# A change to a kernel

A Trainium2 kernel in raw Bass. Each change is traced through the code before it is run; then its result is given, and at the end why.

## The inputs

From the reference program:

~~~python
D_MODEL = 1024
BATCH = 1
SEQ = 1024
DEPTH = 1
DEC_BATCH = 8
DEC_SEQ = 1
PAST_LEN = 4096
PAGE_SIZE = 128
N_HEADS = 8
HEAD_DIM = 64
ATT_DIM = N_HEADS * HEAD_DIM
CONV_DIM = D_MODEL - ATT_DIM
CONV_GROUPS = 8
CONV_WIDTH = 3
Q_BLOCK = 128
EPS = 1e-6
SB_BIAS_INIT = -8.0
PROJ_WIDTHS = (CONV_DIM, CONV_DIM, CONV_DIM, CONV_DIM, ATT_DIM, ATT_DIM, ATT_DIM, ATT_DIM)
PROJ_DIM = 4 * CONV_DIM + 4 * ATT_DIM
kernel_name = "hymba_shortconv_stickbreaking_decode_step"
_drawn_inputs = setup_inputs
def setup_inputs(seed: int = 0) -> dict:
    key = jax.random.key(seed)
    ks = jax.random.split(key, 20)
    n_pages = PAST_LEN // PAGE_SIZE
    n_used = DEC_BATCH * n_pages
    n_pool = n_used + max(1, n_used // 4)
    f32 = jnp.float32
    D = D_MODEL
    page_table = jax.random.permutation(ks[0], n_pool)[:n_used].reshape(DEC_BATCH, n_pages).astype(jnp.int32)
    return {
        "x_prompt": jax.random.normal(ks[1], (BATCH, SEQ, D), f32),
        "x_sample": jax.random.normal(ks[2], (DEC_BATCH, DEC_SEQ, D), f32),
        "c_prompt": jax.random.normal(ks[3], (BATCH, D), f32),
        "c_sample": jax.random.normal(ks[4], (DEC_BATCH, D), f32),
        "cache_k": jax.random.normal(ks[5], (DEPTH, n_pool, PAGE_SIZE, N_HEADS, HEAD_DIM), f32),
        "cache_v": jax.random.normal(ks[6], (DEPTH, n_pool, PAGE_SIZE, N_HEADS, HEAD_DIM), f32),
        "state_conv": jax.random.normal(ks[7], (DEPTH, DEC_BATCH, CONV_WIDTH - 1, CONV_DIM), f32),
        "page_table": page_table,
        "w_ada": jax.random.normal(ks[8], (DEPTH, D, 3 * D), f32) * (0.5 * D ** -0.5),
        "b_ada": jax.random.normal(ks[9], (DEPTH, 3 * D), f32) * 0.02,
        "g_pre": 1.0 + 0.01 * jax.random.normal(ks[10], (DEPTH, D), f32),
        "w_in": jax.random.normal(ks[11], (DEPTH, D, PROJ_DIM), f32) * D ** -0.5,
        "conv_w": jax.random.normal(ks[12], (DEPTH, CONV_WIDTH, CONV_DIM), f32) * CONV_WIDTH ** -0.5,
        "g_conv": 1.0 + 0.01 * jax.random.normal(ks[13], (DEPTH, CONV_DIM), f32),
        "b_sb": SB_BIAS_INIT + 0.1 * jax.random.normal(ks[17], (DEPTH, N_HEADS), f32),
        "g_attn": 1.0 + 0.01 * jax.random.normal(ks[14], (DEPTH, ATT_DIM), f32),
        "w_out": jax.random.normal(ks[15], (DEPTH, CONV_DIM + ATT_DIM, D), f32) * (CONV_DIM + ATT_DIM) ** -0.5,
        "g_post": 1.0 + 0.01 * jax.random.normal(ks[16], (DEPTH, D), f32),
    }
def setup_inputs(seed=0):
    import zlib
    import numpy as np
    out = dict(_drawn_inputs(seed))
    spreads = {}
    factors = {'g_pre': 4.568, 'g_conv': 8.0, 'b_sb': 7.991, 'g_attn': 8.0, 'g_post': 8.0}
    for name, (base, spread) in spreads.items():
        noise = np.random.default_rng([zlib.crc32(name.encode()), seed]).standard_normal(out[name].shape)
        drawn = base * np.exp(spread * noise) if base else spread * noise
        out[name] = __import__('jax').numpy.asarray(drawn.astype(out[name].dtype))
    for name, factor in factors.items():
        out[name] = (out[name] * factor).astype(out[name].dtype)
    return out
~~~

## The kernel

This version passes the check below. Parts that the changes do not touch are left out, as marked.

~~~python
from contextlib import ExitStack
import concourse.bass as bass
from concourse import mybir
F32 = mybir.dt.float32
BF16 = mybir.dt.bfloat16
F32R = mybir.dt.float32r
I32 = mybir.dt.int32
ALU = mybir.AluOpType
ACT = mybir.ActivationFunctionType
AX_X = mybir.AxisListType.X
P = 128
D = 1024
KT = D // P
SEQ = 1024
TT = SEQ // P
NB = 8
NT = SEQ + NB
NTP = SEQ + 32
CH = NT // 3
HALF = 512
GROUPS = HALF // P
HD = 64
NH = 8
QC = 512
# ... lines 25 to 28 left out
CLAMP = 40.0
HIDE = -2.0 ** 100
ADA_AT = (6, 14)
OUT_UNITS = 2 * TT
# ... lines 33 to 39 left out
Q_, K_, V_, GC_, GA_, HC_, CC_, BC_ = range(8)
PART = [4, 5, 6, 3, 7, 0, 2, 1]
# ... lines 42 to 55 stand in the diff
            return parity, slots.index(slot)
    return 0, None
def stick_breaking_mixer(nc, x_prompt, x_sample, c_prompt, c_sample, cache_k, cache_v, state_conv,
# ... lines 59 to 62 left out
    with ctx:
        ctx.enter_context(nc.allow_non_contiguous_dma(reason="per-channel rows of 512 bytes"))
        def sb(name, shape, dt=F32):
            return ctx.enter_context(nc.sbuf_tensor(name, shape, dt))
        def sem(name):
            return ctx.enter_context(nc.semaphore(name))
        hT = sb("hT", [P, KT, NTP])
        xy = sb("xy", [P, TT, D])
        ring = sb("ring", [P, 8192])
        wsl = sb("wsl", [P, 2, KT, P])
        qT = sb("qT", [P, SEQ])
        kT = sb("kT", [P, NT])
        vN = sb("vN", [P, TT, P])
# ... lines 76 to 80 left out
        tmp = sb("tmp", [P, NT])
        oT = sb("oT", [P, SEQ])
# ... lines 83 to 94 stand in the diff
        zd = sb("zd", [P, 2, NH, PAGES])
        zb = sb("zb", [P, NH * PAGES])
        zx = sb("zx", [P, NH * PAGES])
        tsc = zx
        spd = sb("spd", [P, NH * PAGES])
        tsh = sb("tsh", [P, NH, PAGES])
        keep = sb("keep", [P, NH, PAGES])
        apad = sb("apad", [P, NH, PAGES])
# ... lines 103 to 106 left out
        ident = sb("ident", [P, P])
        e32 = sb("e32", [P, 32])
        ntri = sb("ntri", [P, P], F32R)
        nones = sb("nones", [P, P], F32R)
        unseen = sb("unseen", [P, P], BF16)
        ident_b = sb("ident_b", [P, P], BF16)
        ones = sb("ones", [P, P])
        par = sb("par", [P, NPAR])
        bsb = sb("bsb", [P, NH])
# ... lines 116 to 119 left out
        mods = sb("mods", [P, 2 * KT, 9])
# ... lines 121 to 125 left out
        ada_slot = [ring[:, 4096 * i:4096 * (i + 1)].rearrange("p (k c) -> p k c", k=KT) for i in range(2)]
        yT = xy
        kN = oT[:, :].rearrange("p (t c) -> p t c", t=TT)
        qsel = om
# ... lines 130 to 136 stand in the diff
        w_full = [sem(f"w_full{i}") for i in range(2)]
        k_full = [sem(f"k_full{i}") for i in range(4)]
        v_full = [sem(f"v_full{i}") for i in range(4)]; v_used = sem("v_used")
        pool_const = sem("pool_const"); dve_const = sem("dve_const")
# ... lines 141 to 150 left out
        step_dve = sem("step_dve")
        pj_full = sem("pj_full"); pj_free = sem("pj_free")
# ... lines 153 to 162 stand in the diff
        d_zx = sem("d_zx"); d_exp = sem("d_exp"); d_ln = sem("d_ln"); d_sp = sem("d_sp")
        d_t = sem("d_t"); d_a = sem("d_a")
# ... lines 165 to 170 left out
        wo_full = [sem(f"wo_full{k}") for k in range(KT)]; xr_full = [sem(f"xr_full{i}") for i in range(4)]
# ... lines 172 to 217 left out
        def _(sp_e):
# ... lines 219 to 244 left out
            sp_e.dma_start(bsb[:, :], bcast(b_sb, NH)).then_inc(small_in, 16)
# ... lines 246 to 258 left out
            def pair_numbers(seq, r):
                _, numbers = nc.values_load_multi_w_load_instructions(
# ... lines 261 to 280 left out
            def body(g, first, last):
                for t in range(SLOTS):
# ... lines 283 to 291 left out
                    if t == 12:
                        sp_e.wait_ge(pj_free, PJ * g + 8)
                        sp_e.dma_start(v_prompt.rearrange("a b (t p) (g h) d -> g (a b) p t (h d)", p=P, g=GROUPS)[
                            bass.ds(g, 1)].rearrange("a b p t c -> (a b p) t c"), vN[:, :, :]).then_inc(vout, 16)
                    if t == 13:
                        sp_e.wait_ge(ms_free, MS * g + M_KN1 + 1)
                        sp_e.dma_start(k_prompt.rearrange("a b (t p) (g h) d -> g (a b) p t (h d)", p=P, g=GROUPS)[
                            bass.ds(g, 1)].rearrange("a b p t c -> (a b p) t c"), kN[:, :, :]).then_inc(kout, 16)
# ... lines 300 to 302 left out
            def last_values(rrs):
                for rr in rrs:
# ... lines 305 to 311 stand in the diff
            last_values(range(4))
            sp_e.wait_ge(pj_full, PJ * GROUPS)
# ... lines 314 to 317 left out
            def load_residual(t):
                dst = kring[:, t % 4].rearrange("p j c -> p (j c)")
                if t < TT:
# ... lines 321 to 331 left out
            for t in range(TT):
# ... lines 333 to 337 left out
                else:
                    sp_e.dma_start(y_v[t][:, 0:HALF], yo(t)[:, 0:HALF]).then_inc(y_out[t % 2], 16)
                    sp_e.wait_ge(y_ready, TT + 1)
# ... lines 341 to 355 left out
        def _(pool):
            pool.memset(ident[:, :], 0.0).then_inc(pool_const, 1)
            pool.memset(tri, -1.0).then_inc(pool_const, 1)
            pool.memset(half[:, :], -0.5).then_inc(pool_const, 1)
            pool.memset(unseen[:, :], HIDE).then_inc(pool_const, 1)
            pool.memset(ident_b[:, :], 0.0).then_inc(pool_const, 1)
# ... lines 362 to 368 left out
            pool.affine_select(out=ident_b[:, :], in_=ident_b[:, :], compare_op=ALU.not_equal, fill=1.0, base=0,
                               pattern=[[-1, P]], channel_multiplier=1).then_inc(pool_const, 1)
            pool.wait_ge(var_ready, 2)
            pool.tensor_tensor(rs[:, 0:TT], ss[:, 0:TT], half[:, 0:TT], ALU.pow).then_inc(rstd_ready, 1)
            pool.tensor_tensor(rs[0:NB, TT:TT + 1], ss[0:NB, TT:TT + 1], half[0:NB, 0:1], ALU.pow).then_inc(rstd_ready, 1)
            def body(g, first, last):
                for t in range(SLOTS):
# ... lines 376 to 378 left out
                    if not (first and t < 2):
                        pool.wait_ge(red_done, 32 * g + t - 1)
# ... lines 381 to 391 stand in the diff
            for t in range(TT):
                if t == TT - 2:
                    pool.wait_ge(ss_var, 2)
                    pool.tensor_tensor(rs[0:NB, 16:18], ss[0:NB, 16:18], half[0:NB, 0:2], ALU.pow).then_inc(ss_rstd, 1)
                if t == TT - 1:
# ... lines 397 to 402 left out
        def _(act):
            def run(out, in_, func, done, **kw):
                nc.scalar.activation(out, in_, func, **kw).then_inc(done, 1)
# ... lines 406 to 420 left out
            act.wait_ge(ssq, TT)
# ... lines 422 to 441 left out
            def evac(g, first, last, m):
                act.wait_ge(pj_full, PJ * g + m + 1)
                if m % 3 == 2 and 2 <= m <= 17:
                    load_w(g, m // 3 + 2)
                if m in (20, 23) and not last:
                    load_w(g + 1, m // 3 - 6)
                src = ps[:, PJB + m % 2, :]
                if m < 3:
                    n = CH if m < 2 else SEQ - 2 * CH
                    cols = slice(CH * m, CH * m + n)
                    run(qT[:, cols], src[:, 0:n], ACT.Copy, pj_free, scale=HD ** -0.5)
                elif m < 6:
                    run(kT[:, CH * (m - 3):CH * (m - 2)], src[:, 0:CH], ACT.Copy, pj_free)
                elif m < 8:
                    if m == 6 and not first:
                        act.wait_ge(vout, 16 * g)
                    run(vN[:, 4 * (m - 6):4 * (m - 5), :], src.rearrange("p (t c) -> p t c", t=4), ACT.Copy, pj_free)
                elif m == 8:
                    run(vS[:, bass.ds(g * P, P)], src[0:NB, 0:P], ACT.Copy, pj_free)
                else:
                    s, c = (m - 9) // 3, (m - 9) % 3
                    buf, off = ((gcb, 0), (gab, 0), (hcb, 0), (ub, 2), (bcb, 0))[s]
                    if m == 9 and not first:
                        act.wait_ge(group_done, g)
                    run(buf[:, off + CH * c:off + CH * (c + 1)], src[:, 0:CH], ACT.Copy, pj_free)
            def silu_step(g, k, step):
# ... lines 468 to 475 left out
                else:
                    act.wait_ge(s_exp, 2 * g + k + 1)
                    run(tmp[:, :], tmp[:, :], ACT.Ln, s_ln, bias=1.0)
            def silu_end(g, k):
                act.wait_ge(s_min, 2 * g + k + 1)
                run(tmp[:, :], tmp[:, :], ACT.Exp, s_sig)
            def decode_ln(g, k):
                act.wait_ge(d_zx, 2 * g + k + 1)
                run(zx[:, :], zx[:, :], ACT.Exp, d_exp)
                act.wait_ge(d_exp, 2 * g + k + 1)
                run(zx[:, :], zx[:, :], ACT.Ln, d_ln, bias=1.0)
            def decode_a(g, k, first):
                act.wait_ge(d_t, 2 * g + k + 1)
# ... lines 489 to 519 stand in the diff
                            evac(g, first, last, 8)
                    elif t < SLOTS and u % 2 == 1:
                        evac(g, first, last, 9 + u // 2)
# ... lines 523 to 528 left out
                    if t in (18, 24):
                        silu_end(g, int(t == 24))
                    if t == 17:
# ... lines 532 to 539 stand in the diff
                act.wait_ge(ob_ready, g + 1)
                run(tmp[:, 0:SEQ], oT[:, :], ACT.Square, sq_done)
                act.wait_ge(bconv_ready, g + 1)
                run(gab[:, 0:SEQ], hcb[:, 0:SEQ], ACT.Square, sq_done)
            run_groups(act, body, last_differs=True)
            act.wait_ge(ss_rstd, 1)
            for n in range(OUT_UNITS):
                t, j = divmod(n, 2)
                half_cols = slice(HALF * j, HALF * (j + 1))
                if n == LAST_PV + 1:
                    act.wait_ge(e_w, 1)
                    run(tmp[:, 0:64], tmp[:, 64:128], ACT.Square, e_exp)
# ... lines 552 to 566 left out
                if n == SAMPLE_AT + 1:
                    act.wait_ge(s_mix, 1)
                    run(sB, sA, ACT.Square, s_sq, scale=1.0 / 32.0, accum_out=ss[0:NB, 28:29])
        @block.vector
        def _(v):
            links = [0]
            def link(ins, base=None):
                links[0] += 1
                ins.then_inc(step_dve, 1)
                v.wait_ge(step_dve, links[0] if base is None else base + links[0])
            v.memset(ones[:, :], 1.0).then_inc(dve_const, 1)
            v.memset(minus1, -1.0).then_inc(dve_const, 1)
            v.memset(cT, 0.0).then_inc(dve_const, 1)
            v.memset(hT[:, :, SEQ:NTP], 0.0).then_inc(dve_const, 1)
            v.memset(ub[:, 0:2], 0.0).then_inc(dve_const, 1)
# ... lines 582 to 595 stand in the diff
            v.tensor_tensor(cwk, cnat, cwk, ALU.mult).then_inc(c_silu, 1)
            v.wait_ge(cT_full, 1)
            v.tensor_copy(cT[:, :, 0:9], ps[:, MB, 0:9 * KT].rearrange("p (k c) -> p k c", k=KT)).then_inc(cT_copied, 1)
            v.wait_ge(par_full, 1)
            v.tensor_copy(par[:, :], ps[:, DB, 0:NPAR]).then_inc(par_copied, 1)
            v.tensor_copy(stT[:, :, :, :], ps[:, DB, 64:64 + 64].rearrange("p (g b w) -> p g b w", g=GROUPS, b=NB))\
                .then_inc(par_copied, 1)
            v.wait_ge(ssq, TT + 1)
            v.tensor_scalar(ss[:, 0:TT], ss[:, 0:TT], 1.0 / D, EPS, ALU.mult, ALU.add).then_inc(var_ready, 1)
            v.tensor_scalar(ss[0:NB, TT:TT + 1], ss[0:NB, TT:TT + 1], 1.0 / D, EPS, ALU.mult, ALU.add)\
                .then_inc(var_ready, 1)
            v.wait_ge(rstd_ready, 2)
            for t in range(TT):
                v.tensor_scalar(xy[:, t, :], xy[:, t, :], rs[:, t:t + 1], None, ALU.mult).then_inc(x_scaled, 1)
            v.tensor_scalar(xs, xs, rs[0:NB, TT:TT + 1], None, ALU.mult).then_inc(x_scaled, 1)
# ... lines 611 to 613 left out
            v.wait_ge(xT_full, 2 * KT + 1)
# ... lines 615 to 617 left out
            mps = ps[:, MB, 256:256 + 9 * 2 * KT].rearrange("p (k c) -> p k c", c=9)
            link(v.tensor_tensor(mods[:, :, :], mps, par[:, R_BA:R_BA + 16].unsqueeze(2).to_broadcast([P, 16, 9]), ALU.add))
            link(v.tensor_scalar(mods[:, KT:, :], mods[:, KT:, :], 1.0, None, ALU.add))
            link(v.tensor_tensor(mods[:, KT:, :], mods[:, KT:, :],
                                 par[:, R_GP:R_GP + 8].unsqueeze(2).to_broadcast([P, KT, 9]), ALU.mult))
            v.wait_ge(xT_act, KT)
            v.wait_ge(xT_sdve, 1)
            link(v.tensor_tensor(hT[:, :, SEQ:NT], hT[:, :, SEQ:NT], mods[:, KT:, 1:9], ALU.mult))
            v.tensor_tensor(hT[:, :, SEQ:NT], hT[:, :, SEQ:NT], mods[:, 0:KT, 1:9], ALU.add).then_inc(h_ready, 1)
            for c in range(3):
                cols = slice(CH * c, min(CH * (c + 1), SEQ))
# ... lines 629 to 634 stand in the diff
                gs = 3 * n
                if n == 0:
                    v.wait_ge(gate_in, 32)
                v.wait_ge(gate_ps, 2 * n + 1)
                v.tensor_tensor(gps[:, cols], ps[0:NB, DB, :], bb[0:NB, cols], ALU.add).then_inc(gate_step, 1)
                v.wait_ge(gate_step, gs + 1)
                v.tensor_tensor(gps[:, cols], gps[:, cols], gp[0:NB, cols], ALU.mult).then_inc(gate_step, 1)
                v.wait_ge(gate_step, gs + 2)
                v.wait_ge(gate_ps, 2 * n + 2)
                v.tensor_tensor(bb[:, cols], ps[:, DB, :], bb[:, cols], ALU.add).then_inc(gate_step, 1)
                v.wait_ge(gate_step, gs + 3)
                v.tensor_tensor(gp[:, cols], gp[:, cols], bb[:, cols], ALU.mult)
# ... lines 647 to 654 left out
            def seq_q_copy(g, k):
                v.wait_ge(ms_full, MS * g + (M_QB1 if k else M_QB0) + 1)
                v.tensor_copy(qb[:, k, :], ps[:, MB, :]).then_inc(ms_free, 1)
            def body(g, first, last):
# ... lines 659 to 662 left out
                def decode_scores(k):
                    lk(v.tensor_tensor(zb[:, :].rearrange("p (h r) -> p h r", h=NH), zd[:, k],
                                       bsb[:, :].unsqueeze(2).to_broadcast([P, NH, PAGES]), ALU.add))
                    v.tensor_scalar(zx[:, :], zb[:, :], CLAMP, None, ALU.min).then_inc(d_zx, 1)
# ... lines 667 to 669 left out
                def decode_log_weights(k):
# ... lines 671 to 675 left out
                    ins = v.tensor_tensor(zb[:, :], ps[:, MB, 0:256], zb[:, :], ALU.add)
                    ins.then_inc(ms_free, 1)
                    v.wait_ge(ms_free, MS * g + (M_CUM1 if k else M_CUM0) + 1)
                    v.tensor_tensor(zb[:, :], zb[:, :], tsc[:, :], ALU.add).then_inc(d_t, 1)
                def own_heads(parity):
                    seq = 2 * g - parity
                    v.wait_ge(v_used, NQUAD * (seq + 1))
                    v.tensor_tensor(om[:, :].rearrange("p (h d) -> p h d", h=NH),
                                    ps[:, DB, :].rearrange("p (h d) -> p h d", h=NH),
                                    e32[:, 0:NH].unsqueeze(2).to_broadcast([P, NH, HD]), ALU.mult).then_inc(d_om, 1)
                def own_heads_copy(parity):
                    seq = 2 * g - parity
                    v.wait_ge(d_oT, seq + 1)
                    v.tensor_copy(osT[:, :, bass.ds(seq, 1)], ps[:, DB, 0:GROUPS].unsqueeze(2)).then_inc(d_free, 1)
                seq_q(g, 0)
                seq_q_copy(g, 0)
                for t in range(SLOTS):
                    u = t - 8
# ... lines 694 to 726 stand in the diff
                        v.wait_ge(ms_full, MS * g + M_KN0 + t - 8 + 1)
                        v.tensor_copy(kN[:, 4 * (t - 8):4 * (t - 7), :],
                                      ps[:, MB, :].rearrange("p (t c) -> p t c", t=4)).then_inc(ms_free, 1)
                    if t == 10:
                        v.wait_ge(ms_full, MS * g + M_KNS + 1)
                        v.tensor_copy(kS[:, bass.ds(g * P, P)], ps[0:NB, MB, 0:P]).then_inc(ms_free, 1)
# ... lines 733 to 742 left out
                    if t == 17:
                        if not first:
                            own_heads_copy(1)
# ... lines 746 to 751 stand in the diff
                v.wait_ge(pj_free, PJ * g + 21)
                lk(v.tensor_tensor(ub[:, 2:2 + NT], ub[:, 2:2 + NT], hcb[:, :], ALU.mult))
                decode_softplus(1)
                tap = lambda w: par[:, bass.ds(R_CW + 4 * w + g, 1)]
                lk(v.tensor_scalar(hcb[:, 0:SEQ], ub[:, 2:2 + SEQ], tap(2), None, ALU.mult))
                lk(v.scalar_tensor_tensor(hcb[:, 0:SEQ], ub[:, 1:1 + SEQ], tap(1), hcb[:, 0:SEQ], ALU.mult, ALU.add))
                lk(v.scalar_tensor_tensor(hcb[:, 0:SEQ], ub[:, 0:SEQ], tap(0), hcb[:, 0:SEQ], ALU.mult, ALU.add))
# ... lines 759 to 762 left out
                v.scalar_tensor_tensor(yT[:, bass.ds(GROUPS + g, 1), :].rearrange("p a s -> p (a s)"), oT[:, :],
                                       par[:, bass.ds(R_GA + g, 1)], gab[:, 0:SEQ], ALU.mult, ALU.mult)
# ... lines 765 to 772 left out
                v.scalar_tensor_tensor(yT[:, bass.ds(g, 1), :].rearrange("p a s -> p (a s)"), hcb[:, 0:SEQ],
                                       par[:, bass.ds(R_GC + g, 1)], gcb[:, 0:SEQ], ALU.mult, ALU.mult)
                v.wait_ge(sq_done, 2 * g + 1)
                v.tensor_tensor(ssb[:, :], ssb[:, :], tmp[:, 0:SEQ], ALU.add)
                v.wait_ge(sq_done, 2 * g + 2)
                v.tensor_tensor(ssa[:, :], ssa[:, :], gab[:, 0:SEQ], ALU.add).then_inc(group_done, 1)
                v.wait_ge(group_done, g + 1)
                assert links[0] == LINKS, links
            def reduce_pair(g, t):
                v.wait_ge(prod_ready, 32 * g + t + 1)
                r = 2 * (t % 16)
# ... lines 784 to 806 stand in the diff
            def silu_mul(g, x, k):
                v.wait_ge(s_sig, 2 * g + int(k) + 1)
                v.tensor_tensor(x[:, :], x[:, :], tmp[:, :], ALU.mult).then_inc(silu_done, 1)
            def out_copy(g, c):
                v.wait_ge(pv_done, NU * g + (8 if c == 0 else NU))
                if c == 0:
                    v.wait_ge(kout, 16 * (g + 1))
                v.tensor_copy(oT[:, QC * c:QC * (c + 1)], ps[:, OB, :]).then_inc(o_free if c == 0 else ob_ready, 1)
# ... lines 815 to 822 left out
            v.tensor_scalar(ss[:, 0:16], ps[:, MB, 0:16], 1.0 / HALF, EPS, ALU.mult, ALU.add).then_inc(ss_var, 1)
            def last_sequence():
                v.wait_ge(v_used, NQUAD * NB)
                v.tensor_tensor(om[:, :].rearrange("p (h d) -> p h d", h=NH), ps[:, DB, :].rearrange("p (h d) -> p h d", h=NH),
                                e32[:, 0:NH].unsqueeze(2).to_broadcast([P, NH, HD]), ALU.mult).then_inc(d_om, 1)
            def decode_rows():
                v.wait_ge(d_oT, NB)
                v.tensor_copy(osT[:, :, NB - 1:NB], ps[:, DB, 0:GROUPS].unsqueeze(2)).then_inc(d_free, 1)
# ... lines 831 to 847 left out
                v.tensor_copy(qb[0:2, 0, :], ps[0:2, MB, :]).then_inc(conv_sb, 1)
# ... lines 849 to 852 left out
            def sample_mix():
# ... lines 854 to 856 left out
                v.scalar_tensor_tensor(sA, sB, rs[0:NB, 17:18], sA, ALU.mult, ALU.add).then_inc(s_mix, 1)
            def sample_var():
                v.wait_ge(s_sq, 1)
                v.tensor_scalar(ss[0:NB, 22:23], ss[0:NB, 28:29], EPS, None, ALU.add).then_inc(s_var, 1)
            def sample_out():
                v.wait_ge(s_rstd, 1)
                lk(v.scalar_tensor_tensor(sA, sA, rs[0:NB, 22:23], gps, ALU.mult, ALU.mult))
                v.wait_ge(xr_full[TT % 4], 16 * (TT // 4 + 1))
                v.tensor_tensor(sA, sA, kring[0:NB, TT % 4].rearrange("p j c -> p (j c)"), ALU.add).then_inc(ys_ready, 1)
            v.wait_ge(ss_rstd, 1)
            for n in range(OUT_UNITS):
# ... lines 868 to 880 left out
                v.scalar_tensor_tensor(mm_(t)[:, half_cols], ps[:, 2 * (n % 3) + 1, :], rs[:, 8 + t:9 + t],
                                       ma(t)[:, half_cols], ALU.mult, ALU.add).then_inc(m_ready, 1)
# ... lines 883 to 889 left out
                v.scalar_tensor_tensor(ss[:, 20 + t % 2:21 + t % 2], ss[:, sq:sq + 1], EPS, ss[:, sq + 1:sq + 2],
                                       ALU.add, ALU.add).then_inc(m_var, 1)
# ... lines 892 to 895 left out
                for cols in ([slice(0, D)] if t < TT - 1 else [slice(0, HALF), slice(HALF, D)]):
# ... lines 897 to 899 left out
                    v.tensor_tensor(yo(t)[:, cols], yo(t)[:, cols], residual[:, cols], ALU.add).then_inc(y_ready, 1)
        @block.tensor
        def _(pe):
            def mm(out, l, r, start, stop):
                return nc.tensor.matmul(out, l, r, start=start, stop=stop, skip_group_check=True)
            pe.wait_ge(pool_const, POOL_CONSTS)
            pe.wait_ge(c_silu, 1)
            for k in range(KT):
                last = nc.tensor.transpose(ps[:, MB, 9 * k:9 * k + 9], cwk[:, P * k:P * (k + 1)], ident[0:9, 0:9])
            last.then_inc(cT_full, 1)
            pe.wait_ge(small_in, 16 * N_SMALL)
            nc.tensor.transpose(ps[:, DB, 0:NPAR], parN, ident[0:NPAR, 0:NPAR])
# ... lines 912 to 918 stand in the diff
                for k in range(KT):
                    j = k % 4
                    last = mm(ps[32 * j:32 * j + 32, bank, :], lhs(k), ada_slot[n % 2][:, k, :], k < 4, k >= 4)
                return last
            def ada(n):
                if n >= 2:
                    pe.wait_ge(ada_copied, n - 1)
                strips(PJB + n % 2, lambda k: cT[:, k, :], n).then_inc(ada_ps, 1)
            ada(0)
            ada(1)
            pe.wait_ge(x_scaled, TT + 1)
            for n in range(2 * KT):
# ... lines 931 to 949 left out
            strips(DB, lambda k: hT[:, k, SEQ:NTP], 4).then_inc(qs_ps, 1)
            pe.wait_ge(ada_copied, 4)
            def gate_strips(n):
# ... lines 953 to 956 left out
                strips(DB, lambda k: cT[:, k, :], 5 + 2 * n).then_inc(ada_ps, 1)
            def gate_sums(n):
                pe.wait_ge(ada_copied, 5 + n)
                mm(ps[0:NB, DB, :], e32[:, 1:9], ada_cols(2048 + HALF * n, HALF), True, True).then_inc(gate_ps, 1)
# ... lines 961 to 963 left out
            def body(g, first, last_):
                def project(m, part, chunk, ks=range(KT)):
                    if first and part == Q_:
                        pe.wait_ge(h_ready, 1 + KT * (chunk + 1))
                    if ks[0] == 0:
                        if chunk == 0:
                            pe.wait_ge(w_full[part % 2], 16 * (4 * g + part // 2 + 1))
                        if not (first and m < 2):
                            pe.wait_ge(pj_free, PJ * g + m - 1)
                    for k in ks:
                        last = mm(ps[:, PJB + m % 2, 0:CH], wsl[:, part % 2, k, :], hT[:, k, CH * chunk:CH * (chunk + 1)],
                                  k == 0, k == KT - 1)
                    if ks[-1] == KT - 1:
                        last.then_inc(pj_full, 1)
# ... lines 978 to 994 left out
                def spread_q(k):
                    misc_ready(M_QB1 if k else M_QB0)
                    pe.wait_ge(qsel_ready, 2 * g + k + 1)
                    mm(ps[:, MB, :], ones[:, :], qsel[:, :], True, True).then_inc(ms_full, 1)
                def cumulate(k):
                    misc_ready(M_CUM1 if k else M_CUM0)
                    pe.wait_ge(d_sp, 2 * g + k + 1)
                    mm(ps[:, MB, 0:256], ntri[:, :].bitcast(F32), spd[:, :], True, True)
                    mm(ps[:, MB, 256:512], nones[:, :].bitcast(F32), spd[:, :], True, True).then_inc(ms_full, 1)
# ... lines 1004 to 1007 left out
                    value_quad(2 * g - parity, quad)
                def own_heads_T(parity):
# ... lines 1010 to 1047 stand in the diff
                        if not first:
# ... lines 1049 to 1057 stand in the diff
                        for j in range(4):
                            last = nc.tensor.transpose(ps[:, MB, P * j:P * (j + 1)],
                                                       kT[:, P * (4 * n + j):P * (4 * n + j + 1)], ident[:, :])
                    else:
                        last = nc.tensor.transpose(ps[0:NB, MB, 0:P], kT[:, SEQ:NT], ident[:, :])
                    last.then_inc(ms_full, 1)
                for t in range(8):
                    if t < 3:
                        project(t, Q_, t)
                    elif t < 6:
                        project(t, K_, t - 3)
# ... lines 1069 to 1078 left out
                for t in range(8, SLOTS + 2):
                    u = t - 8
# ... lines 1081 to 1099 stand in the diff
                        key_rows(t - 8)
                    if first and t == 9:
# ... lines 1102 to 1108 left out
                outputs(NU - 2)
                project(23, BC_, 2)
# ... lines 1111 to 1217 left out
~~~

## The check

Each version is built for the chip and then run in the instruction-level simulator with its race detector on. The run must end, and the outputs must be finite and agree with the reference within bounds. A version can fail by a data race, a semaphore race, a deadlock, NaN or inf, wrong values, a read of memory that it has not written, or a refusal by the build. The simulator fills memory that was never written with NaN and refuses most reads of bytes that still belong to an earlier tile.

## Change 1, to the kernel above

~~~diff
--- before.py
+++ after.py
@@ -42,14 +42,18 @@
 PJ = 24
 MS = 7
 M_QB0, M_KN0, M_KN1, M_KNS, M_QB1, M_CUM0, M_CUM1 = range(MS)
-UNITS = [(c, i, h) for c in range(2) for i in range(4 * c + 3, -1, -1) for h in range(2)]
+PARTS = [(t, 0, t + 1) for t in range(4)]
+for t in range(4, TT):
+    PARTS += [(t, t - 3, 4), (t, 0, t - 3)]
+UNITS = [(t, b0, nb, h) for t, b0, nb in PARTS for h in range(2)]
 NU = len(UNITS)
-RUPD = [u for u, (c, i, h) in enumerate(UNITS) if i > 0]
+CARRIED = [u for u, (t, b0, nb, h) in enumerate(UNITS) if t >= 4 and b0 == 0]
+CARRIES = [u for u, (t, b0, nb, h) in enumerate(UNITS) if b0 > 0]
 R_BA, R_GP, R_CW, R_GC, R_GA, NPAR = 0, 16, 24, 36, 40, 44
 LINKS = 10
+EVEN_KS = 2
 def first_col(u):
-    c, i, h = UNITS[u]
-    return max(0, P * (i - 4 * c))
+    return QC - P * UNITS[u][2]
 def quad_of(slot):
     for parity, slots in ((1, (1, 3, 5, 7, 8, 10, 12, 14)), (0, (22, 24, 26, 28, 30, 31, 32, 33))):
         if slot in slots:
@@ -83,12 +87,12 @@
         ssa = sb("ssa", [P, SEQ])
         ssb = sb("ssb", [P, SEQ])
         sp = sb("sp", [P, 2, QC])
-        sp_hi = sb("sp_hi", [P, 2, QC], F32R)
-        sp_lo = sb("sp_lo", [P, 2, QC], F32R)
+        zc = sb("zc", [P, 3, QC])
+        rise = sb("rise", [P, 2, QC + 1])
+        sums = sb("sums", [P, 2, QC])
+        carry = sb("carry", [P, 2])
+        bsh = sb("bsh", [P, NH])
         av = sb("av", [P, 4, QC])
-        later = sb("later", [P, 2, QC])
-        later_hi = sb("later_hi", [P, QC], F32R)
-        later_lo = sb("later_lo", [P, QC], F32R)
         qsP = sb("qsP", [P, HALF])
         qb = sb("qb", [P, 2, HALF])
         prod = sb("prod", [P, 2, 2 * HALF])
@@ -130,7 +134,7 @@
         gps = rows[0:NB, :]
         kS, vS = rows[32:32 + NB, 0:HALF], rows[32:32 + NB, HALF:D]
         ps = ctx.enter_context(nc.psum_tensor("ps", [P, 8, HALF], F32))
-        Z, OB, PJB, DB, MB = 0, 3, 4, 6, 7
+        Z, TB, OB, PJB, DB, MB = 0, 2, 3, 4, 6, 7
         c_in = sem("c_in"); small_in = sem("small_in"); gate_in = sem("gate_in")
         x_in = [sem(f"x_in{i}") for i in range(2)]
         ada_full = [sem(f"ada_full{i}") for i in range(2)]
@@ -153,10 +157,9 @@
         ms_full = sem("ms_full"); ms_free = sem("ms_free")
         qsel_ready = sem("qsel_ready")
         z_full = sem("z_full"); zc_ready = sem("zc_ready"); exp_done = sem("exp_done")
-        ln_done = sem("ln_done"); sp_ready = sem("sp_ready")
-        hi_ready = sem("hi_ready"); lo_ready = sem("lo_ready")
-        later_hi_ready = sem("later_hi_ready"); later_lo_ready = sem("later_lo_ready")
-        c_full = sem("c_full"); later_ready = sem("later_ready")
+        ln_done = sem("ln_done"); rise_ready = sem("rise_ready")
+        scan_done = sem("scan_done"); carry_ready = sem("carry_ready"); lw_ready = sem("lw_ready")
+        lwT_full = sem("lwT_full")
         a_ready = sem("a_ready"); pv_done = sem("pv_done")
         o_free = sem("o_free")
         prod_ready = sem("prod_ready"); red_done = sem("red_done")
@@ -305,7 +308,7 @@
                     load_v(NB - 1, rr, NQUAD * (NB - 1) + rr // 2 - 1)
             sp_e.wait_ge(z_full, NU * GROUPS)
             load_wo(WO_ORDER[0])
-            sp_e.wait_ge(lo_ready, NU * GROUPS)
+            sp_e.wait_ge(scan_done, NU * GROUPS)
             load_wo(WO_ORDER[1])
             sp_e.wait_ge(pj_full, PJ * GROUPS - 3)
             load_wo(WO_ORDER[2])
@@ -381,11 +384,6 @@
                     pool.tensor_tensor(
                         prod[:, t % 2].rearrange("p (j c) -> p j c", j=2), kring[:, t % 4],
                         qb[:, t // 16].unsqueeze(1).to_broadcast([P, 2, HALF]), ALU.mult).then_inc(prod_ready, 1)
-                    if t - 10 in RUPD:
-                        u = t - 10
-                        pool.wait_ge(later_hi_ready, len(RUPD) * g + RUPD.index(u) + 1)
-                        pool.tensor_tensor(later_lo[:, first_col(u):QC], later[:, UNITS[u][2], first_col(u):QC],
-                                           later_hi[:, first_col(u):QC], ALU.subtract).then_inc(later_lo_ready, 1)
             run_groups(pool, body)
             pool.wait_ge(ss_var, 1)
             pool.tensor_tensor(rs[:, 0:16], ss[:, 0:16], half[:, 0:16], ALU.pow).then_inc(ss_rstd, 1)
@@ -489,31 +487,30 @@
                 if not (first and k == 0):
                     act.wait_ge(v_used, 16 * g + NQUAD * k)
                 run(apad[:, :, :], zb[:, :].rearrange("p (h r) -> p h r", h=NH), ACT.Exp, d_a)
+            def weights(g, u, first):
+                act.wait_ge(lwT_full, NU * g + u + 1)
+                if not (first and u < 4):
+                    act.wait_ge(pv_done, NU * g + u - 3)
+                run(av[:, u % 4, 0:P * UNITS[u][2]], ps[:, TB, 0:P * UNITS[u][2]], ACT.Exp, a_ready)
             def body(g, first, last):
                 act.preload_act_table_set(ACT_SET)
                 for t in range(SLOTS + 1):
                     u = t - 8
                     if 0 <= u < NU:
-                        lo, z = first_col(u), sp[:, u % 2, first_col(u):QC]
+                        lo, head = first_col(u), UNITS[u][3]
+                        act.wait_ge(z_full, NU * g + u + 1)
+                        if not (first and u < 2):
+                            act.wait_ge(lw_ready, NU * g + u - 1)
+                        run(rise[:, u % 2, lo:QC], ps[:, Z + u % 2, 0:QC - lo], ACT.Relu, rise_ready,
+                            bias=bsh[:, bass.ds(2 * g + head, 1)])
+                    if u >= 2:
+                        weights(g, u - 2, first)
+                    if 0 <= u < NU:
+                        z = sp[:, u % 2, lo:QC]
                         act.wait_ge(zc_ready, NU * g + u + 1)
-                        run(z, z, ACT.Exp, exp_done)
+                        run(z, zc[:, u % 3, lo:QC], ACT.Exp, exp_done)
                         act.wait_ge(exp_done, NU * g + u + 1)
                         run(z, z, ACT.Ln, ln_done, bias=1.0)
-                    if 1 <= u <= NU:
-                        v, lo = u - 1, first_col(u - 1)
-                        head = UNITS[v][2]
-                        act.wait_ge(c_full, NU * g + v + 1)
-                        if not (first and v < 4):
-                            act.wait_ge(pv_done, NU * g + v - 3)
-                        run(av[:, v % 4, lo:QC], ps[:, Z + v % 3, lo:QC], ACT.Exp, a_ready,
-                            bias=bsb[:, bass.ds(2 * g + head, 1)])
-                    if 0 <= u < NU:
-                        act.wait_ge(sp_ready, NU * g + u + 1)
-                        run(sp_hi[:, u % 2, first_col(u):QC], z, ACT.Copy, hi_ready)
-                    if u - 2 in RUPD:
-                        w, lo = u - 2, first_col(u - 2)
-                        act.wait_ge(later_ready, len(RUPD) * g + RUPD.index(w) + 1)
-                        run(later_hi[:, lo:QC], later[:, UNITS[w][2], lo:QC], ACT.Copy, later_hi_ready)
                     if t < 8:
                         evac(g, first, last, t)
                         if t == 7:
@@ -532,8 +529,9 @@
                         decode_ln(g, 0)
                     if t == 19:
                         decode_a(g, 0, first)
+                evac(g, first, last, 21)
+                weights(g, NU - 1, first)
                 decode_ln(g, 1)
-                evac(g, first, last, 21)
                 evac(g, first, last, 22)
                 evac(g, first, last, 23)
                 decode_a(g, 1, first)
@@ -582,14 +580,15 @@
             v.memset(ssb[:, :], 0.0).then_inc(dve_const, 1)
             v.memset(keep[:, :, :], 1.0).then_inc(dve_const, 1)
             v.memset(tsh[:, :, :], 0.0).then_inc(dve_const, 1)
-            v.wait_ge(dve_const, 8)
+            v.memset(rise[:, :, QC:QC + 1], 0.0).then_inc(dve_const, 1)
+            v.wait_ge(dve_const, 9)
             v.memset(keep[:, :, 0:1], 0.0).then_inc(dve_const, 1)
             v.wait_ge(pool_const, POOL_CONSTS)
             v.tensor_reduce(e32[:, :], ident[:, :].rearrange("p (a i) -> p i a", a=4), AX_X, ALU.add)\
                 .then_inc(dve_const, 1)
             v.tensor_copy(ntri[:, :], tri).then_inc(dve_const, 1)
             v.tensor_copy(nones[:, :], minus1).then_inc(dve_const, 1)
-            v.wait_ge(dve_const, 12)
+            v.wait_ge(dve_const, 13)
             v.wait_ge(c_act, 3)
             v.scalar_tensor_tensor(cwk, cnat, 0.0, cwk, ALU.min, ALU.subtract).then_inc(c_w, 1)
             v.wait_ge(c_act, 4)
@@ -629,6 +628,7 @@
                 for k in range(KT):
                     v.tensor_scalar(hT[:, k, cols], hT[:, k, cols], mods[:, KT + k, 0:1], mods[:, k, 0:1],
                                     ALU.mult, ALU.add).then_inc(h_ready, 1)
+            link(v.tensor_scalar(bsh[:, :], bsb[:, :], -CLAMP, None, ALU.add))
             PRO = links[0]
             def gates(n):
                 cols = slice(HALF * n, HALF * (n + 1))
@@ -694,33 +694,21 @@
                     if t == 17:
                         v.wait_ge(red_done, 32 * g + 16)
                         decode_scores(0)
+                    if u >= 1 and u % 2 == 0:
+                        log_weights(g, u - 1, first)
                     if u >= 0:
-                        c, i, h = UNITS[u]
-                        lo = first_col(u)
+                        lo, h = first_col(u), UNITS[u][3]
                         v.wait_ge(z_full, NU * g + u + 1)
-                        if not (first and u < 2):
-                            v.wait_ge(lo_ready, NU * g + u - 1)
-                        if u - 2 in RUPD:
-                            v.wait_ge(later_ready, len(RUPD) * g + RUPD.index(u - 2) + 1)
-                        v.tensor_scalar(sp[:, u % 2, lo:QC], ps[:, Z + u % 3, lo:QC], bsb[:, bass.ds(2 * g + h, 1)],
-                                        CLAMP, ALU.add, ALU.min).then_inc(zc_ready, 1)
+                        if not (first and u < 3):
+                            v.wait_ge(lwT_full, NU * g + u - 2)
+                        v.tensor_scalar(zc[:, u % 3, lo:QC], ps[:, Z + u % 2, 0:QC - lo],
+                                        bsb[:, bass.ds(2 * g + h, 1)], CLAMP, ALU.add, ALU.min).then_inc(zc_ready, 1)
+                    if u >= 1 and u % 2 == 1:
+                        log_weights(g, u - 1, first)
                     if t > 0:
                         reduce_pair(g, t - 1)
-                    if u >= 0:
-                        v.wait_ge(ln_done, NU * g + u + 1)
-                        v.scalar_tensor_tensor(sp[:, u % 2, lo:QC], ps[:, Z + u % 3, lo:QC],
-                                               bsb[:, bass.ds(2 * g + h, 1)], sp[:, u % 2, lo:QC],
-                                               ALU.add, ALU.max).then_inc(sp_ready, 1)
                     if t == 18:
                         out_copy(g, 0)
-                    if u >= 1:
-                        add_later(g, u - 1, first)
-                    if u >= 0:
-                        if not (first and u < 2):
-                            v.wait_ge(c_full, NU * g + u - 1)
-                        v.wait_ge(hi_ready, NU * g + u + 1)
-                        v.tensor_tensor(sp_lo[:, u % 2, lo:QC], sp[:, u % 2, lo:QC], sp_hi[:, u % 2, lo:QC],
-                                        ALU.subtract).then_inc(lo_ready, 1)
                     if first and t in (6, 12):
                         gates(t // 12)
                     if t in (8, 9):
@@ -746,6 +734,7 @@
                         decode_softplus(0)
                     if t == 19:
                         decode_log_weights(0)
+                log_weights(g, NU - 1, first)
                 reduce_pair(g, SLOTS - 1)
                 v.wait_ge(red_done, 32 * g + 32)
                 decode_scores(1)
@@ -784,23 +773,26 @@
                 v.tensor_reduce(zd[:, t // 16, :, r:r + 2],
                                 prod[:, t % 2].rearrange("p (j h d) -> p h j d", j=2, h=NH), AX_X, ALU.add)\
                     .then_inc(red_done, 1)
-            def add_later(g, u, first):
-                c, i, h = UNITS[u]
-                lo, di = first_col(u), i - 4 * c
-                if u not in RUPD:
-                    return
-                before = RUPD.index(u) - 1
-                if before > 0:
-                    v.wait_ge(later_lo_ready, len(RUPD) * g + before)
-                elif not first:
-                    v.wait_ge(later_lo_ready, len(RUPD) * g)
-                fresh = P if di >= 0 else 0
-                if fresh:
-                    ins = v.tensor_copy(later[:, h, lo:lo + P], sp[:, u % 2, lo:lo + P])
-                if lo + fresh < QC:
-                    ins = v.tensor_tensor(later[:, h, lo + fresh:QC], later[:, h, lo + fresh:QC],
-                                          sp[:, u % 2, lo + fresh:QC], ALU.add)
-                ins.then_inc(later_ready, 1)
+            def log_weights(g, u, first):
+                h = UNITS[u][3]
+                lo, par_ = first_col(u), u % 2
+                back = lambda ap: ap[:, ::-1]
+                v.wait_ge(rise_ready, NU * g + u + 1)
+                v.wait_ge(ln_done, NU * g + u + 1)
+                if not (first and u < 2):
+                    v.wait_ge(lw_ready, NU * g + u - 1)
+                start = 0.0
+                if u in CARRIED:
+                    v.wait_ge(carry_ready, len(CARRIED) * g + CARRIED.index(u) + 1)
+                    start = carry[:, h:h + 1]
+                v.tensor_tensor_scan(back(sums[:, par_, lo:QC]), back(rise[:, par_, lo + 1:QC + 1]),
+                                     back(sp[:, par_, lo:QC]), start, ALU.add, ALU.add).then_inc(scan_done, 1)
+                v.wait_ge(scan_done, NU * g + u + 1)
+                if u in CARRIES:
+                    v.tensor_tensor(carry[:, h:h + 1], sums[:, par_, 0:1], rise[:, par_, 0:1], ALU.add)\
+                        .then_inc(carry_ready, 1)
+                v.tensor_tensor(zc[:, u % 3, lo:QC], zc[:, u % 3, lo:QC], sums[:, par_, lo:QC], ALU.subtract)\
+                    .then_inc(lw_ready, 1)
             def silu_min(g, x, k):
                 v.wait_ge(s_ln, 2 * g + int(k) + 1)
                 v.scalar_tensor_tensor(tmp[:, :], x[:, :], 0.0, tmp[:, :], ALU.min, ALU.subtract).then_inc(s_min, 1)
@@ -912,7 +904,7 @@
             for g in range(GROUPS):
                 last = nc.tensor.transpose(ps[:, DB, 64 + 16 * g:80 + 16 * g], stN[:, g, :], ident[0:16, 0:16])
             last.then_inc(par_full, 1)
-            pe.wait_ge(dve_const, 12)
+            pe.wait_ge(dve_const, 13)
             pe.wait_ge(cT_copied, 1)
             def strips(bank, lhs, n):
                 pe.wait_ge(ada_full[n % 2], 16 * (n // 2 + 1))
@@ -1010,38 +1002,34 @@
                     pe.wait_ge(d_om, 2 * g - parity + 1)
                     heads_T(2 * g - parity)
                 def scores(u):
-                    c, i, _ = UNITS[u]
-                    lo = first_col(u)
+                    t, b0, nb, _ = UNITS[u]
                     if u == 0:
                         pe.wait_ge(pj_free, PJ * g + 6)
                     if not (first and u == 0):
-                        pe.wait_ge(a_ready, NU * g + u - 1)
+                        pe.wait_ge(zc_ready, NU * g + u)
+                        pe.wait_ge(rise_ready, NU * g + u)
+                    diagonal = b0 + nb - 1 == t
                     for h in range(2):
                         rows_ = slice(HD * h, HD * (h + 1))
-                        z = mm(ps[:, Z + (u + h) % 3, lo:QC], kT[rows_, P * i:P * (i + 1)],
-                               qT[rows_, QC * c + lo:QC * (c + 1)], True, False)
-                        if i < 4 * c:
+                        z = mm(ps[:, Z + h, 0:P * nb], qT[rows_, P * t:P * (t + 1)],
+                               kT[rows_, P * b0:P * (b0 + nb)], True, False)
+                        if not diagonal:
                             z.then_inc(z_full, 1)
-                    if i >= 4 * c:
+                    if diagonal:
                         for h in range(2):
-                            mm(ps[:, Z + (u + h) % 3, lo:lo + P], ident_b[:, :], unseen[:, :], False, False)\
+                            mm(ps[:, Z + h, P * (nb - 1):P * nb], unseen[:, :], ident_b[:, :], False, False)\
                                 .then_inc(z_full, 1)
-                def suffix(u):
-                    c, i, h = UNITS[u]
-                    lo, di = first_col(u), i - 4 * c
-                    seen = min(QC, lo + (P if di >= 0 else 0))
-                    pe.wait_ge(hi_ready, NU * g + u + 1)
-                    mm(ps[:, Z + u % 3, lo:QC], ntri[:, :], sp_hi[:, u % 2, lo:QC], False, False)
-                    if seen < QC:
-                        pe.wait_ge(later_hi_ready, len(RUPD) * g + RUPD.index(u - 2) + 1)
-                        mm(ps[:, Z + u % 3, seen:QC], nones[:, :], later_hi[:, seen:QC], False, False)
-                        pe.wait_ge(later_lo_ready, len(RUPD) * g + RUPD.index(u - 2) + 1)
-                        mm(ps[:, Z + u % 3, seen:QC], nones[:, :], later_lo[:, seen:QC], False, False)
-                    pe.wait_ge(lo_ready, NU * g + u + 1)
-                    mm(ps[:, Z + u % 3, lo:QC], ntri[:, :], sp_lo[:, u % 2, lo:QC], False, True).then_inc(c_full, 1)
+                def turn(u):
+                    lo, nb = first_col(u), UNITS[u][2]
+                    pe.wait_ge(lw_ready, NU * g + u + 1)
+                    if not (first and u == 0):
+                        pe.wait_ge(a_ready, NU * g + u)
+                    for j in range(nb):
+                        last = nc.tensor.transpose(ps[:, TB, P * j:P * (j + 1)],
+                                                   zc[:, u % 3, lo + P * j:lo + P * (j + 1)], ident[:, :])
+                    last.then_inc(lwT_full, 1)
                 def outputs(u):
-                    c, i, _ = UNITS[u]
-                    lo = first_col(u)
+                    t, b0, nb, _ = UNITS[u]
                     pe.wait_ge(a_ready, NU * g + u + 2)
                     if u == 0:
                         pe.wait_ge(pj_free, PJ * g + 8)
@@ -1049,9 +1037,14 @@
                             pe.wait_ge(ob_ready, g)
                     if u == 8:
                         pe.wait_ge(o_free, g + 1)
-                    for h in range(2):
-                        mm(ps[HD * h:HD * (h + 1), OB, lo:QC], vN[:, i, HD * h:HD * (h + 1)],
-                           av[:, (u + h) % 4, lo:QC], i == 4 * c + 3, i == 0).then_inc(pv_done, 1)
+                    cols = slice(P * (t % 4), P * (t % 4 + 1))
+                    for j in range(nb):
+                        for h in range(2):
+                            o = mm(ps[HD * h:HD * (h + 1), OB, cols], vN[:, b0 + j, HD * h:HD * (h + 1)],
+                                   av[:, (u + h) % 4, P * j:P * (j + 1)],
+                                   j == 0 and (t < 4 or b0 > 0), j == nb - 1 and b0 == 0)
+                            if j == nb - 1:
+                                o.then_inc(pv_done, 1)
                 def key_rows(n):
                     misc_ready(M_KN0 + n)
                     if n < 2:
@@ -1081,19 +1074,16 @@
                     if u % 2 == 0 and u >= 4:
                         outputs(u - 4)
                     page_values(t)
+                    if u < NU and u % 2 == 0:
+                        scores(u)
+                    if u >= 2:
+                        turn(u - 2)
                     if u < NU:
-                        if u % 2 == 0:
-                            scores(u)
                         m = 9 + u // 2
-                        ks = range(0, 4) if u % 2 == 0 else range(4, 8)
-                        part, chunk = GC_ + (m - 9) // 3, (m - 9) % 3
-                        project(m, part, chunk, ks[0:2])
+                        ks = range(0, EVEN_KS) if u % 2 == 0 else range(EVEN_KS, KT)
+                        project(m, GC_ + (m - 9) // 3, (m - 9) % 3, ks)
                     else:
                         project(21 + u - NU, BC_, u - NU)
-                    if 1 <= u <= NU:
-                        suffix(u - 1)
-                    if u < NU:
-                        project(m, part, chunk, ks[2:4])
                     if t == 19:
                         cumulate(0)
                     if t in (8, 9, 10):
~~~

### Trace

1. The hunks in order.
- Constants: `UNITS` becomes (t, b0, nb, h); `CARRIED`, `CARRIES` and `EVEN_KS` are new; `first_col` changes.
- SBUF: `sp_hi`, `sp_lo` and the three `later` tensors go; `zc`, `rise`, `sums`, `carry`, `bsh` come.
- PSUM: `Z` keeps banks 0 and 1; bank 2 becomes `TB`.
- Semaphores: `rise_ready`, `scan_done`, `carry_ready`, `lw_ready`, `lwT_full` replace the hi/lo/later set.
- SP: a `load_wo` waits on `scan_done`.
- Pool: the `later_lo` subtraction goes.
- ACT: Relu into `rise`, Exp from `zc`, `weights` from `TB`; `evac` 21 moves ahead of `decode_ln(g, 1)`.
- DVE: one more memset, `bsh`, `zc`, `log_weights`.
- PE: `scores` swaps operands, `turn` replaces `suffix`, `outputs` is rewritten, `project` is split 2/6.

2. Unit counts. `PARTS` has 4 + 8 = 12 entries, so NU = 24, as in the old list (8 + 16). `CARRIES` = 8, 9, 12, 13, 16, 17, 20, 21; `CARRIED` = 10, 11, 14, 15, 18, 19, 22, 23. Each carried unit is its source plus 2, with the same head, so the indices match, eight per group. Units 0..7 are t = 0..3, which agrees with `out_copy` waiting for 8 and with `u == 8` waiting for `o_free`.

3. Space. Removed: 4096 + 4096 + 4096 + 2048 + 2048 = 16384 bytes per partition. Added: 6144 + 4104 + 4096 + 8 + 32 = 14384. The footprint shrinks.

4. Is the arithmetic the same? The old softplus was max(z, ln(1+exp(min(z,40)))). That equals ln(1+exp(min(z,40))) + relu(z−40), and `bsh` is b−40. The wanted log weight is z_i minus the sum of softplus for keys ≥ i. Since z − relu(z−40) = min(z,40), which is `zc`, the subtrahend is `sp` inclusive plus `rise` of later keys only. The scan reads `rise` one column later, with column QC zeroed. The carry `sums[0] + rise[0]` supplies the omitted first rise. Both agree.

5. Mask. Old: identity.T @ `unseen`, laid out [k, q]. New: `unseen`.T @ identity, laid out [q, k], matching the swapped score operands. A hidden entry is −2^100: softplus 0, rise 0, Exp 0. In the fp32 transpose, that value stays finite. No NaN arises.

6. PSUM bits in OB. At t < 4 each part starts with `j == 0` and finishes within one call. At t = 4, `outputs(8)` starts and `outputs(10)` continues without a start; no start in those quadrants falls between them. Heads occupy partitions 0–63 and 64–127, different quadrants, so the Trainium skill's zero-region rule (a start clears the bank over the written quadrants) harms nothing. A later t clears only bits of finished columns. In Z, the mask follows its own bank's start.

7. Slot reuse. `zc[u%3]`: DVE waits `lwT_full` ≥ u−2, so unit u−3 is transposed. The in-place subtraction waits `ln_done` u+1, after ACT's Exp read it. `sp` and `rise`: ACT waits `lw_ready` ≥ u−1 before Relu(u), which covers scan u−2 and, by VectorE's FIFO, the carry add. `sums` is held by the same count; scan to its readers is held by `scan_done`. `av[u%4]`: `pv_done` ≥ u−3 means unit u−4's last matmul is complete, and matmuls complete in program order. `TB`: `turn(u)` waits `a_ready` u, so the previous Exp has read the bank.

8. Score banks. At u = 2, `scores` waits `zc_ready` and `rise_ready` ≥ 2, covering both readers of both banks. At g = 1, u = 0 both thresholds are 24. The last user, unit 23, is covered for the epilogue by `turn(23)` waiting `lw_ready`, and bank 2 by `outputs(22)` waiting `a_ready` 24.

9. Can ACT and DVE read one Z bank together? Relu(u) and the `zc` tensor_scalar both wait `z_full` u+1, and nothing orders one against the other. Both only read, so no value depends on their order. The Trainium skill nevertheless says that two engines' accesses to one bank and quadrant collide on silicon, reads against reads included. The old loop kept these two engines' reads of one Z bank apart. Whether the simulator's detector counts two reads is not settled by the printed lines. This remains open.

10. First trips and deadlock. u = 0: `scores(0)`, Relu, zc, Exp, Ln. u = 1: DVE does zc(1), then log weights 0. PE at u = 2 waits for both zc and rise, issues `scores(2)`, then `turn(0)`. ACT Relu(2) needs `lw_ready` 1, already on its way, then `weights(0)` needs `turn(0)`. DVE at u = 2 does log weights 1 (ln from slot 1), then zc(2). Middle, u = 10: `outputs(6)` needs `a_ready` 8 from `weights(7)` at ACT u = 9, which needs `turn(7)` at PE u = 9. `out_copy` then gets `pv_done` 8. No cycle.

11. Last trips. PE u = 24: `outputs(20)`, `turn(22)`, `project(21)` with `pj_free` 20 available. ACT: `weights(22)`, evac 21, `weights(23)`. PE u = 25: `turn(23)` needs `lw_ready` 24, issued after the DVE loop, and `a_ready` 23; then `project(22)`. ACT `weights(23)` needs `pv_done` 20 from `outputs(18)`. `outputs(22)` then gets 24. It drains. Project halves still meet: k = 0..1, then 2..7.

12. First reads. `rise[..., QC]` is memset and waited for: the first wait grows 8 → 9, the total 12 → 13, PE included. `bsh` is written after `bsb` arrived (`par_full` follows PE's `small_in` wait), and linked before `PRO`. ACT's first read of it comes through `z_full`; the closing edge is the `qsel_ready` wait in `spread_q(0)`, whose DVE producer follows `bsh`. The call's place on PE is left out, but `ms_full` numbering puts it before the first `key_rows`.

13. Operands. The scan takes fp32 SBUF inputs at partition 0, with a reversed unit step and a [P,1] initial value. The printed lines show nothing illegal, and relu is in every table set. `scan_done` 24·GROUPS means every `sp` read is finished before that `load_wo`; its destination is left out.

14. Counts, formulas and reuse close. The riskiest new access is the unordered pair of reads in step 9; its writes are fenced by `pe.wait_ge(rise_ready, NU * g + u)` with its `zc_ready` twin. As a forecast, passing is likelier than not, with a bank-conflict report as the main alternative.

Verdict before the run: it passes the check (chance of passing: 69 in 100).

### Result

The version failed with a data race.

~~~text
PsumBankConflict: PSUM bank conflict (core 0): Activation READ(ps) and the earlier DVE READ(ps) both use PSUM bank 0, partitions 0-31, and nothing orders them: the earlier instruction is DVE instruction #82 and engine Activation is only synchronized with DVE instructions through #77.
Prior Instruction I-7751 : DVE TensorScalarPtr wait:S[z_full]>=1 out=[dt.float32@zc_set+384:[[1536, 128], [1, 128]]] in=[dt.float32@ps_set:[[4096, 128], [1, 128]], dt.float32@bsb_set:[[8, 128], [1, 1]], 40] op0=AluOpType.add reverse0=False op1=AluOpType.min reverse1=False apply_transpose=False is_tensor_scalar_addr=False is_scalar_tensor_tensor=False is_tensor_tensor_scan=False negate_second_output=False  update:S[zc_ready]++1
Current Instruction I-5597 : ACT Activation wait:S[z_full]>=1 out=[dt.float32@rise_set+384:[[1026, 128], [1, 128]]] in=[dt.float32@ps_set:[[4096, 128], [1, 128]], dt.float32@bsh_set:[[8, 128], [1, 1]], 1, 0] func=ActivationFunctionType.Relu  update:S[rise_ready]++1
~~~

## Trying a fix

Step 9 left this pair open. The current access is the ACT Relu into `rise`, the prior one DVE's `zc` tensor_scalar (DVE #82). Both wait only `z_full` >= 1 and read bank 0, while Activation knows DVE only through #77. A repair must order Relu(u) after `zc`(u), in every slot.

~~~diff
--- before.py
+++ after.py
@@ -500,4 +500,5 @@
                         lo, head = first_col(u), UNITS[u][3]
                         act.wait_ge(z_full, NU * g + u + 1)
+                        act.wait_ge(zc_ready, NU * g + u + 1)
                         if not (first and u < 2):
                             act.wait_ge(lw_ready, NU * g + u - 1)
@@ -508,5 +509,4 @@
                     if 0 <= u < NU:
                         z = sp[:, u % 2, lo:QC]
-                        act.wait_ge(zc_ready, NU * g + u + 1)
                         run(z, zc[:, u % 3, lo:QC], ACT.Exp, exp_done)
                         act.wait_ge(exp_done, NU * g + u + 1)
~~~

`zc_ready` at u+1 shows that DVE's read of the bank is finished before Relu(u), and it orders `bsh` too. `scores` already waits for both readers before rewriting. The moved wait now precedes `weights(u - 2)`, but `zc`(u) needs only `turn(u - 3)`, whose `a_ready` comes from `weights(u - 4)`, so no cycle appears in the printed lines. The main risk is a hidden second fault in the scan, the matmul groups or a left-out line. Chance of passing: 80 in 100.

The patched version passed the check.

The run confirms that the moved wait ends the reported conflict. The patch cures the fault; the patched version was not run on a chip. It gives up the overlap of Relu(u) with the `zc` read, and the kept `z_full` wait is now redundant. The forecast's "`zc`(u) needs only `turn(u - 3)`" is false: `zc`(u) also waits for `z_full` and, at even u from 2, follows `log_weights(g, u - 1, first)`, still without a cycle. The sentence that a repair "must order Relu(u) after `zc`(u)" is too strict: either order keeps the two reads apart, so `zc`(u) could wait for `rise_ready` instead.

## Why change 1 failed

The deciding rule is in the Trainium skill's PSUM page: two engines on one bank and 32-partition quadrant collide, reads against reads included. Before the change, ACT's read of a Z bank waited for `c_full`, which followed DVE's reads. By that page a chip would be harmed whenever the reads overlap: `PSUM_COLLISION`, status 1004, mostly wrong data for the readers. Not run on a chip.

The trace in hindsight. Step 9 found the exact pair and cited the deciding rule, then left it open: "Whether the simulator's detector counts two reads is not settled by the printed lines." Its remark "Both only read, so no value depends on their order" contradicts the page it cites, where colliding readers mostly get wrong data. An unordered same-bank pair that the page calls a hardware error should have decided the forecast. Step 14 again named the pair unordered and said, truly, that its writes were "fenced by `pe.wait_ge(rise_ready, NU * g + u)` with its `zc_ready` twin"; those waits hold PE's next write back and order nothing between Relu(u) and `zc`(u).

Step 12 named `spread_q(0)` as the edge for `bsh` from lines partly left out. The printed `h_ready` waits in `project` do not give that edge, since `bsh` is issued after the last `h_ready` increment. A place before the first `key_rows` would not prove it either, since in slot 8 PE issues `scores(0)` ahead of `key_rows(t - 8)`. The message does not name that pair, and in the patched version the `zc_ready` wait before the Relu orders it.

To carry over. When a change adds a second engine's read of a PSUM bank in the same 32-partition quadrant, look for a wait, or a chain of waits, that orders one reader after the other: a shared wait on the matmul's signal does not, and two reads at the same time collide as well.
